# A change to a kernel

A Trainium2 kernel in raw Bass. Each change is traced through the code before it is run; then its result is given, and at the end why.

## The inputs

From the reference program:

~~~python
D_MODEL = 1024
BATCH = 1
SEQ = 512
DEPTH = 1
CHUNK = 64
Q_BLOCK = 128
FOX_HEADS = 8
FOX_HEAD_DIM = 64
FOX_WIDTH = FOX_HEADS * FOX_HEAD_DIM
DIFF_HEADS = 4
DIFF_HALF_DIM = 64
DIFF_HEAD_DIM = 2 * DIFF_HALF_DIM
DIFF_WIDTH = DIFF_HEADS * DIFF_HEAD_DIM
MIX_WIDTH = FOX_WIDTH + DIFF_WIDTH
IN_COLS = 3 * FOX_WIDTH + FOX_HEADS + 3 * DIFF_WIDTH
PEER_HEADS = 8
PEER_N_KEYS = 128
PEER_N_EXPERTS = PEER_N_KEYS * PEER_N_KEYS
PEER_HALF_DIM = 128
PEER_QUERY_DIM = 2 * PEER_HALF_DIM
PEER_TOPK = 16
PEER_TOKEN_BLOCK = 128
RMS_EPS = 1e-6
kernel_name = "hybrid_fox_diffattn_peer_block"
_drawn_inputs = setup_inputs
def setup_inputs(seed: int = 0) -> dict:
    key = jax.random.key(seed)
    ks = jax.random.split(key, 17)
    f32 = jnp.float32
    n = lambda k, shape, sc: jax.random.normal(k, shape, f32) * sc
    return {
        "x": n(ks[0], (BATCH, SEQ, D_MODEL), 1.0),
        "norm1_g": 1.0 + n(ks[1], (DEPTH, D_MODEL), 0.02),
        "w_in": n(ks[2], (DEPTH, D_MODEL, IN_COLS), D_MODEL ** -0.5),
        "b_f": 2.5 + n(ks[3], (DEPTH, FOX_HEADS), 0.5),
        "lambda_q1": n(ks[4], (DEPTH, DIFF_HALF_DIM), 0.1),
        "lambda_k1": n(ks[5], (DEPTH, DIFF_HALF_DIM), 0.1),
        "lambda_q2": n(ks[6], (DEPTH, DIFF_HALF_DIM), 0.1),
        "lambda_k2": n(ks[7], (DEPTH, DIFF_HALF_DIM), 0.1),
        "subln_g": 1.0 + n(ks[8], (DEPTH, DIFF_HEAD_DIM), 0.02),
        "w_out": n(ks[9], (DEPTH, MIX_WIDTH, D_MODEL), MIX_WIDTH ** -0.5),
        "norm2_g": 1.0 + n(ks[10], (DEPTH, D_MODEL), 0.02),
        "peer_w_q": n(ks[11], (DEPTH, D_MODEL, PEER_HEADS * PEER_QUERY_DIM), D_MODEL ** -0.5),
        "peer_sub_keys": n(ks[12], (DEPTH, PEER_HEADS, 2, PEER_N_KEYS, PEER_HALF_DIM), PEER_HALF_DIM ** -0.5),
        "peer_u": n(ks[13], (DEPTH, PEER_N_EXPERTS, D_MODEL), D_MODEL ** -0.5),
        "peer_v": n(ks[14], (DEPTH, PEER_N_EXPERTS, D_MODEL), 0.5),
        "final_g": 1.0 + n(ks[15], (D_MODEL,), 0.02),
    }
def setup_inputs(seed=0):
    import zlib
    import numpy as np
    out = dict(_drawn_inputs(seed))
    spreads = {}
    factors = {}
    for name, (base, spread) in spreads.items():
        noise = np.random.default_rng([zlib.crc32(name.encode()), seed]).standard_normal(out[name].shape)
        drawn = base * np.exp(spread * noise) if base else spread * noise
        out[name] = __import__('jax').numpy.asarray(drawn.astype(out[name].dtype))
    for name, factor in factors.items():
        out[name] = (out[name] * factor).astype(out[name].dtype)
    return out
~~~

## The kernel

This version passes the check below. Parts that the changes do not touch are left out, as marked.

~~~python
import math
from contextlib import ExitStack
import concourse.bass as bass
from concourse import mybir
F32 = mybir.dt.float32
I32 = mybir.dt.int32
U32 = mybir.dt.uint32
ALU = mybir.AluOpType
ACT = mybir.ActivationFunctionType
AX = mybir.AxisListType.X
P = 128
HALF_BANK = 256
BANK = 512
# ... lines 14 to 17 left out
GROUPS = [[0], [1, 2, 3]]
HOSTS = 1
SHARE_ATTEND = [1.5, 2.2, 3.3, 4.4]
# ... lines 21 to 23 left out
TURN_LAG, VALUES_LAG = 3, 4
COLS = 4
# ... lines 26 to 30 left out
S_RING = 6
# ... lines 32 to 43 left out
def build(nc, x, g1_cols, slabs, f_cols, b_f, lambda_q1, lambda_k1, lambda_q2, lambda_k2, subln_g,
          norm2_g, sub_cols, peer_u, peer_v, peer_uv, final_g, out):
    _, SEQ, D = x.shape
    KC = D // P
    FH = b_f.shape[1]
    HD = lambda_q1.shape[1]
    DH = subln_g.shape[1]
    NDH = D // 2 // DH
    FW = FH * HD
# ... lines 53 to 56 left out
    SLAB = HALF_BANK
    CHUNK = 64
    slopes = [2.0 ** (-8.0 * (i + 1) / NDH) for i in range(NDH)]
    HEADS = TILES * PH
    max_n = P * max(len(g) for g in GROUPS)
    in_kinds = []
    for kind, base in (("qa", 0), ("ka", FW), ("va", 2 * FW),
                       ("qb", 3 * FW + FH), ("kb", 4 * FW + FH), ("vb", 5 * FW + FH)):
        for c in range(0, FW, SLAB):
            in_kinds.append((kind, base + c, c))
    N_IN, N_OUT = len(in_kinds), (D // BANK) ** 2
    ITEMS = FH + NDH
    MAPS = FH + 2 * NDH
    def maps_of(item):
        return [item] if item < FH else [FH + 2 * (item - FH), FH + 2 * (item - FH) + 1]
    def item_of(m):
# ... lines 73 to 80 stand in the diff
    item_no = {ti: i for i, ti in enumerate(item_list)}
    map_list = [(t, m) for t, it in item_list for m in maps_of(it)]
    map_no = {tm: i for i, tm in enumerate(map_list)}
    def parts_of(g, s):
        return list(range(len(GROUPS[g]))) if in_rows(g, s) else [0, 1]
    def turned(g, s):
        return len(GROUPS[g]) == 1 and in_kinds[s][0] not in ("va", "vb")
    def in_rows(g, s):
        return in_kinds[s][0] in ("va", "vb") or turned(g, s)
    def projections(g, lo, hi):
        ps = []
        for s in range(lo, hi):
            ps += [("project", g, s, q) for q in parts_of(g, s)]
            if s > 0 and turned(g, s - 1) and s > lo:
                ps += [("turn", g, s - 1)]
        assert not turned(g, hi - 1)
        return ps
# ... lines 98 to 104 stand in the diff
            by_rows = in_rows(p[1], p[2]) if kind == "project" else tiles == 1
            if kind == "query" and by_rows and p[2] % 2:
                return 1
            return SHARE_ROWS[0] if by_rows else SHARE_COLS[0] + SHARE_COLS[1] * tiles
        return {"norm1": 4, "xT": 2, "forget": 6, "mix": 4, "mixT": 1, "turn": 1, "selq": 2, "norm2": 4, "hT": 2, "lambda": 1, "lamrow": 1, "keys": 1.0 * tiles}[kind]
    def woven(a, b):
        def placed(ps):
            total, at, out = sum(share(p) for p in ps), 0.0, []
# ... lines 113 to 116 left out
        return [p for _, p in sorted(placed(a) + placed(b), key=lambda x: x[0])]
    def normed(g, t):
        return [("norm1", g, t), ("xT", g, t)]
    def pieces_of(g):
        tiles, last = GROUPS[g], GROUPS[g][-1]
        ps = normed(g, tiles[0])
        fox_in = projections(g, 0, N_IN // 2)
        values_at = fox_in.index(("project", g, 4, 0))
        ps += fox_in[:values_at] + [("forget", g)] + fox_in[values_at:values_at + 1] + [("selq", g, tiles[0])] + fox_in[values_at + 1:]
# ... lines 126 to 141 stand in the diff
        ps += woven(dif, [("outproj", g, s, t) for s in range(N_OUT // 2) for t in tiles])
        for s in range(N_OUT // 2, N_OUT):
            for t in tiles:
                if s == N_OUT // 2 and t == last:
                    ps += [("mixT", g, t, 1)]
                ps += [("outproj", g, s, t)]
                if s == N_OUT - 1 and t == tiles[0]:
                    ps += [("norm2", g, t)]
        ps += [("hT", g, tiles[0])]
        for t in tiles[1:]:
            ps += [("norm2", g, t), ("hT", g, t)]
        queries = []
        for hd in range(PH):
# ... lines 155 to 158 left out
            if g + 1 < len(GROUPS) and hd in range(PH // 2, PH // 2 + len(GROUPS[g + 1]) - 1):
                queries += normed(g + 1, GROUPS[g + 1][hd - PH // 2 + 1])
# ... lines 161 to 165 left out
    cut_at = first_pieces.index(("keys", 0, EARLY_HEADS - 1)) + 1
    BEFORE, later = first_pieces[:cut_at], first_pieces[cut_at:] + pieces_of(1)
    AFTER = [[] for _ in range(SLOTS * GAPS)]
    total, at = sum(share(p) for p in later), 0.0
# ... lines 170 to 178 left out
    for p in ORDER:
        kind, slab_used = p[0], None
        if kind == "mixT":
            MM.append(("mixT", p[2], p[3]))
# ... lines 183 to 202 left out
    mm_no = {name: i for i, name in enumerate(MM)}
    xs_no, xs_prev, reader = {}, {}, None
    for p in ORDER:
        if p[0] in ("norm1", "mix", "norm2"):
# ... lines 207 to 209 left out
            if kind != "mix":
                reader = ("xT" if kind == "norm1" else "hT", t, 1)
    squares = {name: i + 1 for i, name in enumerate(n for n in xs_no if n[0] != "mix")}
    def mm_done(name):
        return mm_no[name] + 1
    ON_SCALAR = ("project", "turn", "mixT", "hT", "query", "keys")
    with ExitStack() as ctx:
        def sb(name, shape, dt=F32):
            return ctx.enter_context(nc.sbuf_tensor(name, shape, dt))
# ... lines 219 to 241 left out
        s_maps = map_mem[:, 0:S_RING * SEQ].rearrange("p (s n) -> p s n", s=S_RING)
        pT = map_mem[:, S_RING * SEQ:4 * D].rearrange("p (s n) -> p s n", s=2)
        mix = sb("mix", [P, D])
        staged = mix[:, FW:D].rearrange("p (a n) -> p a n", a=2)
# ... lines 246 to 249 left out
        subkT = sb("subkT", [P, 2 * PH, K1])
        ident = sb("ident", [P, P])
        diag = sb("diag", [P, COLS, P])
        wf = sb("wf", [P, KC, FH])
        bf = sb("bf", [FH, 1])
# ... lines 255 to 261 stand in the diff
        ones_row = sb("ones_row", [1, P])
        lam_in = sb("lam_in", [1, 4, HD])
        lam_s = sb("lam_s", [1, 8])
# ... lines 265 to 273 stand in the diff
        tk_i = sb("tk_i", [P, 2, TOPK], U32)
        tk_if = sb("tk_if", [P, 2, TOPK])
        tk_w = sb("tk_w", [P, 2, K1])
        cand = sb("cand", [P, TOPK, TOPK])
        top_v = sb("top_v", [P, TOPK])
# ... lines 279 to 312 left out
        o_b = bank("o")
# ... lines 314 to 321 left out
        mm_full = sem("mm_full")
# ... lines 323 to 330 left out
        selq_ready = sem("selq_ready")
        sc_full, sc_drained = sem("sc_full"), sem("sc_drained")
        exp_done = sem("exp_done")
        comb_done = sem("comb_done")
        tr_full, tr_drained = sem("tr_full"), sem("tr_drained")
        pv_done = sem("pv_done")
        o_drained = sem("o_drained")
# ... lines 338 to 386 left out
        def _(sp):
            sp.dma_start(h[:, 0, :], x[0, 0:P, :]).then_inc(x_in[0], 16)
            sp.dma_start(g1c[:, :], g1_cols).then_inc(g1_in, 16)
            def load_slab(n):
                g, sl = slab_order[n]
                place, before = slab_place(n)
                if before >= 0:
                    sp.wait_ge(mm_full, slab_last_use[slab_order[before]] + 1)
# ... lines 395 to 404 left out
            sp.dma_start(g2b[:, :], norm2_g.broadcast_to([P, D])).then_inc(gains_in, 16)
# ... lines 406 to 410 left out
            sp.dma_start(gfb[:, :], final_g.rearrange("(a n) -> a n", a=1).broadcast_to([P, D])).then_inc(out_done, 16)
# ... lines 412 to 418 left out
        def _(pool):
            nc.gpsimd.memset(ident[:, :], 0.0).then_inc(pool_const, 1)
# ... lines 421 to 440 left out
            def gather_row(n, c):
# ... lines 442 to 447 left out
                elif place == FREED_ROWS:
                    pool.wait_ge(mm_full, len(MM))
# ... lines 450 to 470 left out
        def _(pe):
# ... lines 472 to 476 left out
            def transposes(name, src):
                b = mm_bank(name)
                for j in range(4):
                    last = nc.tensor.transpose(b[:, j * P:(j + 1) * P], src(j), ident[:, :])
                last.then_inc(mm_full, 1)
# ... lines 482 to 485 left out
            def rows_out(name, j, w):
                bk = mm_bank(name)
                for c in range(KC):
                    last = nc.tensor.matmul(bk[:, 0:SLAB], actT[:, c, j * P:(j + 1) * P], w[:, c, :],
                                            start=(c == 0), stop=(c == KC - 1))
                last.then_inc(mm_full, 1)
            def cols_out(name, n, w, q):
                bk = mm_bank(name)
                for c in range(KC):
                    last = nc.tensor.matmul(bk[:, 0:n], w[:, c, q * P:(q + 1) * P], actT[:, c, 0:n],
                                            start=(c == 0), stop=(c == KC - 1))
                last.then_inc(mm_full, 1)
            def turn(name, at):
                bk = mm_bank(name)
                for q in range(2):
                    last = nc.tensor.transpose(bk[:, q * P:(q + 1) * P], staged[:, at, q * P:(q + 1) * P], ident[:, :])
                last.then_inc(mm_full, 1)
            def piece(kind, *p):
# ... lines 504 to 507 left out
                elif kind == "project":
                    g, sl, q = p
                    w = slab(g, sl)
                    pe.wait_ge(*emptied(("xT", GROUPS[g][0], 1)))
# ... lines 512 to 519 left out
                elif kind == "forget":
                    n = P * len(GROUPS[p[0]])
                    pe.wait_ge(consts_in, 16 * 7)
                    bk = mm_bank((kind, *p))
                    for c in range(KC):
                        last = nc.tensor.matmul(bk[0:FH, 0:n], wf[:, c, :], actT[:, c, 0:n], start=(c == 0), stop=(c == KC - 1))
                    last.then_inc(mm_full, 1)
                elif kind == "lamrow":
                    pe.wait_ge(dve_const, 1)
                    nc.tensor.matmul(mm_bank(("lamrow",))[:, 0:1], ones_row[:, :], lam_s[0:1, 4:5],
                                     start=True, stop=True).then_inc(mm_full, 1)
                elif kind == "attend":
                    attend(*p)
                elif kind == "mixT":
                    g, t, hf = p
                    if hf == 0:
                        pe.wait_ge(o_drained, half_no[(t, 0)] + 1)
                    else:
                        pe.wait_ge(xs_ready, xs_no[("mix", t)])
                    transposes(("mixT", t, hf), lambda j: mix[:, (4 * hf + j) * P:(4 * hf + j + 1) * P])
                elif kind == "outproj":
# ... lines 541 to 543 left out
                    pe.wait_ge(*emptied(("mixT", t, hf)))
                    bk, j = mm_bank((kind, *p)), GROUPS[g].index(t)
                    for c in range(KC // 2):
                        last = nc.tensor.matmul(bk[:, :], qT[:, KC // 2 * hf + c, j * P:(j + 1) * P], w[:, c, :],
                                                start=(c == 0), stop=(c == KC // 2 - 1))
                    last.then_inc(mm_full, 1)
# ... lines 550 to 553 left out
                elif kind == "query":
                    g, c2 = p
                    pe.wait_ge(*emptied(("hT", GROUPS[g][-1], 1)))
                    if len(GROUPS[g]) > 1:
                        cols_out((kind, *p), P * len(GROUPS[g]), slab(g, N_IN + N_OUT + c2 // 2), c2 % 2)
# ... lines 559 to 563 left out
                elif kind == "keys":
                    g, hd = p
                    pe.wait_ge(*emptied(("query", g, 2 * hd + 1)))
                    pe.wait_ge(subk_in, 16)
                    for j, t in enumerate(GROUPS[g]):
                        bk = mm_bank(("keys", hd, t))
                        for sd in range(2):
                            c2 = 2 * hd + sd
# ... lines 572 to 588 stand in the diff
                            pe.wait_ge(sc_drained, k + 1 - len(sc_b))
                        bk = sc_b[k % len(sc_b)]
                        if m < FH:
                            lo, ch = HD * (m % 2), m // 2
                        else:
                            lo, ch = HD * ((m - FH) % 2), KC // 2 + (m - FH) // 2
# ... lines 595 to 604 stand in the diff
                    else:
                        pe.wait_ge(comb_done, NDH * t + it - FH + 1)
                    if k >= 1:
                        pe.wait_ge(tr_drained, k)
                    slot = map_no[(t, maps_of(it)[0])] % S_RING
# ... lines 610 to 620 stand in the diff
                    vcol = col if it < FH else FW + col
                    for q in range(t + 1):
                        last = nc.tensor.matmul(o_b[:, col:col + w], pT[:, k % 2, q * P:(q + 1) * P], v_all[:, q, vcol:vcol + w],
                                                start=(q == 0), stop=(q == t))
                    last.then_inc(pv_done, 1)
            def peer_group(n, g0):
                for c in range(g0, g0 + COLS):
# ... lines 628 to 632 left out
                    for half in range(2):
                        last = nc.tensor.matmul(acc[half][:, :], diag[:, c % COLS, :], v_row(n, c)[:, half * BANK:(half + 1) * BANK],
                                                start=(n % PH == 0 and c == 0), stop=(n % PH == PH - 1 and c == TOPK - 1))
                    last.then_inc(v_used, 1)
# ... lines 637 to 649 left out
        def _(act):
            asked = [0]
            given = [0]
            def mm_wait(name):
                act.wait_ge(mm_full, mm_done(name))
# ... lines 655 to 657 left out
            def root(dst, src, scale, count=None):
# ... lines 659 to 661 left out
                nc.scalar.activation(dst, src, ACT.Sqrt, scale=scale, bias=eps[:, 0:1]).then_inc(act_norm, 1)
            def norm_rows(kind, t, st):
                if xs_prev[(kind, t)] is not None:
                    act.wait_ge(mm_full, mm_done(xs_prev[(kind, t)]))
                if xs_no[(kind, t)] > 1:
                    act.wait_ge(xs_ready, xs_no[(kind, t)] - 1)
                nc.scalar.activation(xs[:, :], h[:, t, :], ACT.Square, accum_out=stat[:, st:st + 1]).then_inc(squared, 1)
                act.wait_ge(squared, squares[(kind, t)])
                nc.scalar.activation(stat[:, st + 1:st + 2], stat[:, st:st + 1], ACT.Sqrt, scale=1.0 / D,
                                     bias=eps[:, 0:1]).then_inc(act_norm, 1)
# ... lines 672 to 674 left out
            def piece(kind, *p):
# ... lines 676 to 683 left out
                elif kind == "project":
                    g, sl, q = p
                    n = P * len(GROUPS[g])
                    knd, _, col = in_kinds[sl]
# ... lines 688 to 690 left out
                    elif knd in ("va", "vb"):
                        col += FW if knd == "vb" else 0
                        nc.scalar.activation(v_all[:, GROUPS[g][q], col:col + SLAB], bk[:, 0:SLAB], ACT.Copy).then_inc(mm_copied, 1)
                    else:
# ... lines 695 to 698 left out
                        else:
                            nc.scalar.activation(qT[:, ch, 0:n], bk[:, 0:n], ACT.Copy, scale=query_scale(knd, ch)).then_inc(mm_copied, 1)
                elif kind == "turn":
                    g, sl = p
                    knd, _, col = in_kinds[sl]
                    bk = mm_wait((kind, *p))
                    for q in range(2):
                        ch = col // P + q + (KC // 2 if knd in ("qb", "kb") else 0)
                        if knd in ("ka", "kb"):
                            last = nc.scalar.activation(kv_t[:, ch, 0:P], bk[:, q * P:(q + 1) * P], ACT.Copy)
                        else:
                            last = nc.scalar.activation(qT[:, ch, 0:P], bk[:, q * P:(q + 1) * P], ACT.Copy, scale=query_scale(knd, ch))
                    last.then_inc(mm_copied, 1)
                elif kind == "mixT":
                    g, t, hf = p
                    j = GROUPS[g].index(t)
                    bk = mm_wait(("mixT", t, hf))
                    if hf == 0:
                        nc.scalar.activation(qT[:, 0:4, j * P:(j + 1) * P], four(bk), ACT.Copy).then_inc(mm_copied, 1)
                    else:
                        act.wait_ge(dve_const, 1)
                        nc.scalar.activation(qT[:, 4:8, j * P:(j + 1) * P], four(bk), ACT.Copy, scale=sub_c[:, 0:1]).then_inc(mm_copied, 1)
                elif kind == "hT":
                    g, t = p
                    j = GROUPS[g].index(t)
# ... lines 724 to 726 left out
                elif kind == "query":
                    g, c2 = p
                    n = P * len(GROUPS[g])
                    bk = mm_wait((kind, *p))
                    if len(GROUPS[g]) > 1:
# ... lines 732 to 734 left out
                    else:
                        for q in range(2):
                            last = nc.scalar.activation(qyT[:, (c2 - 1 + q) % 3, 0:n], bk[:, q * P:(q + 1) * P], ACT.Copy)
                        last.then_inc(mm_copied, 1)
                elif kind == "keys":
                    g, hd = p
                    for t in GROUPS[g]:
                        bk = mm_wait(("keys", hd, t))
                        nc.scalar.activation(key_sc[:, PH * t + hd, :], bk[:, 0:2 * K1], ACT.Copy).then_inc(mm_copied, 1)
                elif kind == "lambda":
# ... lines 745 to 747 left out
                    nc.scalar.activation(lam_s[0:1, 2:4], lam_s[0:1, 0:2], ACT.Exp).then_inc(act_norm, 1)
                elif kind == "forget":
                    n = P * len(GROUPS[p[0]])
                    asked[0] += 1
                    act.wait_ge(norm_ask, asked[0])
                    nc.scalar.activation(e_f[:, 0:n], e_f[:, 0:n], ACT.Exp, scale=-1.0).then_inc(act_norm, 1)
                    given[0] += 2
# ... lines 755 to 774 stand in the diff
                        nc.scalar.activation(pT[:, k % 2, 0:nk], tr_b[:, 0:nk], ACT.Copy).then_inc(tr_drained, 1)
            def gate_exp(n):
                act.wait_ge(topk_step, TK * n + TK_NEG)
                nc.scalar.activation(gexp[:, :], top_v[:, :], ACT.Exp, bias=gneg[:, 0:1], accum_out=gsum[:, 0:1]).then_inc(gexp_done, 1)
            def gelu(n, par, g0):
                act.wait_ge(dot_done, TOPK * n + g0 + COLS)
                nc.scalar.activation(gel[:, par, g0:g0 + COLS], hid[:, par, g0:g0 + COLS], ACT.Gelu).then_inc(gelu_done, 1)
            def peer_group(n, par, g0):
                gelu(n, par, g0)
                act.wait_ge(coef_done, GRP * n + g0 // COLS + 1)
                for c in range(COLS):
                    act.wait_ge(v_used, TOPK * n + g0 + c + 1 - COLS)
                    nc.scalar.activation(diag[:, c, :], ident[:, :], ACT.Copy,
                                         scale=coef[:, par, g0 + c:g0 + c + 1]).then_inc(diag_done, 1)
            def fin_rt(t):
                act.wait_ge(fin_step, FIN * t + 1)
                nc.scalar.activation(stat[:, 7:8], stat[:, 6:7], ACT.Sqrt, scale=1.0 / D, bias=eps[:, 0:1]).then_inc(fin_root, 1)
# ... lines 792 to 817 left out
        def _(dve):
# ... lines 819 to 821 left out
            def link(ins):
                chain[0] += 1
                ins.then_inc(dve_chain, 1)
                dve.wait_ge(dve_chain, chain[0])
            def from_act(ins, steps=1):
                ins.then_inc(norm_ask, 1)
                rooted[0] += steps
                dve.wait_ge(act_norm, rooted[0])
            def mm_wait(name):
                dve.wait_ge(mm_full, mm_done(name))
# ... lines 832 to 837 stand in the diff
            def piece(kind, *p):
                if kind == "norm1":
                    g, t = p
                    dve.wait_ge(x_in[t], 16)
                    norm_root()
                    link(nc.vector.reciprocal(stat[:, 2:3], stat[:, 1:2]))
                    nc.vector.tensor_scalar(xs[:, :], h[:, t, :], stat[:, 2:3], None, ALU.mult).then_inc(xs_ready, 1)
                elif kind == "xT":
                    g, t = p
                    j = GROUPS[g].index(t)
                    if j == 0 and g > 0:
                        dve.wait_ge(mm_full, mm_done(("query", g - 1, 2 * PH - 1)))
                    for hf in range(2):
                        bk = mm_wait(("xT", t, hf))
                        nc.vector.tensor_tensor(out=actT[:, 4 * hf:4 * hf + 4, j * P:(j + 1) * P], in0=four(bk),
                                                in1=g1c[:, 4 * hf:4 * hf + 4].unsqueeze(2).broadcast_to([P, 4, P]),
                                                op=ALU.mult).then_inc(mm_drained, 1)
                elif kind == "forget":
                    g, = p
                    n, t0 = P * len(GROUPS[g]), P * GROUPS[g][0]
                    dve.wait_ge(consts_in, 16 * 7)
                    bk = mm_wait(("forget", g))
                    nc.vector.tensor_scalar(z_f[:, 0:n], bk[0:FH, 0:n], bf[:, 0:1], None, ALU.add).then_inc(mm_drained, 1)
                    dve.wait_ge(*emptied(("forget", g)))
                    from_act(nc.vector.scalar_tensor_tensor(out=e_f[:, 0:n], in0=z_f[:, 0:n], scalar=-1.0, in1=z_f[:, 0:n],
                                                            op0=ALU.mult, op1=ALU.max), 2)
                    link(nc.vector.scalar_tensor_tensor(out=z_f[:, 0:n], in0=z_f[:, 0:n], scalar=0.0, in1=e_f[:, 0:n],
                                                        op0=ALU.min, op1=ALU.subtract))
                    init = 0.0 if t0 == 0 else c_all[:, t0 - 1:t0]
                    link(nc.vector.tensor_tensor_scan(c_all[:, t0:t0 + n], ones[0:FH, :].broadcast_to([FH, n]), z_f[:, 0:n],
                                                      init, ALU.mult, ALU.add))
                    for lo in (0, HD):
# ... lines 870 to 881 stand in the diff
                    from_act(nc.vector.tensor_reduce(lam_s[0:1, 0:2], lam_in[:, 0:2, :], AX, ALU.add))
                    link(nc.vector.tensor_tensor(out=lam_s[0:1, 5:6], in0=lam_s[0:1, 3:4], in1=lam_s[0:1, 2:3], op=ALU.subtract))
                    link(nc.vector.tensor_scalar(sub_c[:, :], sub_c[:, :], 1.0 - LAMBDA_INIT, None, ALU.mult))
                    nc.vector.tensor_scalar(lam_s[0:1, 4:5], lam_s[0:1, 5:6], LAMBDA_INIT, None, ALU.subtract).then_inc(dve_const, 1)
                elif kind == "lamrow":
                    bk = mm_wait(("lamrow",))
                    nc.vector.tensor_copy(neglam[:, :], bk[:, 0:1]).then_inc(mm_drained, 1)
                    dve.wait_ge(*emptied(("lamrow",)))
                elif kind == "attend":
                    attend(*p)
                elif kind == "mix":
                    g, t = p
                    dve.wait_ge(pv_done, item_no[(t, ITEMS - 1)] + 1)
                    if t > 0:
                        dve.wait_ge(mm_full, mm_done(("mixT", t - 1, 1)))
                    nc.vector.tensor_copy(mix[:, FW:D], o_b[:, :]).then_inc(o_drained, 1)
                    dve.wait_ge(o_drained, half_no[(t, 1)] + 1)
                    if xs_prev[("mix", t)] is not None:
                        dve.wait_ge(mm_full, mm_done(xs_prev[("mix", t)]))
# ... lines 901 to 909 stand in the diff
                    bk = mm_wait((kind, *p))
                    if sl >= N_OUT // 2:
                        dve.wait_ge(*emptied(("outproj", g, sl - N_OUT // 2, t)))
                    hs = h[:, t, sl % 2 * BANK:(sl % 2 + 1) * BANK]
                    nc.vector.tensor_tensor(out=hs, in0=bk[:, :], in1=hs, op=ALU.add).then_inc(mm_drained, 1)
                elif kind == "norm2":
                    g, t = p
                    dve.wait_ge(*emptied(("outproj", g, N_OUT - 1, t)))
                    norm_root()
                    if t == 0:
                        dve.wait_ge(gains_in, 16)
# ... lines 921 to 931 stand in the diff
                        if k >= S_RING:
                            t0, m0 = map_list[k - S_RING]
                            dve.wait_ge(tr_full, item_no[(t0, item_of(m0))] + 1)
# ... lines 935 to 961 stand in the diff
                dve.wait_ge(*emptied(("keys", n % PH, n // PH)))
                def after(k):
                    after_topk(n, k)
                s1 = [key_sc[:, n, 0:K1], key_sc[:, n, K1:2 * K1]]
                for q in range(2):
                    nc.vector.max(tk_v[:, q, 0:8], s1[q]).then_inc(topk_step, 1)
                for q in range(2):
                    after(q + 1)
                    nc.vector.match_replace(tk_w[:, q, :], tk_v[:, q, 0:8], s1[q], -HUGE).then_inc(topk_step, 1)
                for q in range(2):
                    nc.vector.max_index(tk_i[:, q, 0:8], tk_v[:, q, 0:8], s1[q]).then_inc(topk_step, 1)
# ... lines 973 to 978 left out
                nc.vector.tensor_tensor(out=cand[:, :, :], in0=tk_v[:, 0, :].unsqueeze(2).broadcast_to([P, TOPK, TOPK]),
                                        in1=tk_v[:, 1, :].unsqueeze(1).broadcast_to([P, TOPK, TOPK]),
                                        op=ALU.add).then_inc(topk_step, 1)
                after(10)
                nc.vector.tensor_copy(tk_if[:, :, :], tk_i[:, :, :]).then_inc(topk_step, 1)
            def topk_second(n, par, part):
# ... lines 985 to 1008 left out
                elif part == 6:
                    after(20)
                    nc.vector.tensor_tensor(out=onehot[:, :, :], in0=top_hlf[:, :, :].rearrange("p a b -> p (a b)").unsqueeze(2).broadcast_to([P, 2 * TOPK, TOPK]),
                                            in1=iota_f[:, :].unsqueeze(1).broadcast_to([P, 2 * TOPK, TOPK]),
                                            op=ALU.is_equal).then_inc(topk_step, 1)
                elif part == 7:
                    for q in range(2):
                        after(21)
                        oh = onehot[:, q * TOPK:(q + 1) * TOPK, :]
                        nc.vector.tensor_tensor(out=oh, in0=oh, in1=tk_if[:, q, :].unsqueeze(1).broadcast_to([P, TOPK, TOPK]),
                                                op=ALU.mult).then_inc(topk_step, 1)
                else:
                    after(23)
                    nc.vector.tensor_reduce(picked[:, :, :].rearrange("p a b -> p (a b)"), onehot[:, :, :], AX, ALU.add).then_inc(topk_step, 1)
# ... lines 1023 to 1025 left out
                    nc.vector.scalar_tensor_tensor(out=eidx[n % 3][:, :], in0=picked[:, 0, :], scalar=float(K1), in1=picked[:, 1, :],
                                                   op0=ALU.mult, op1=ALU.add).then_inc(topk_step, 1)
                    nc.vector.tensor_scalar(gneg[:, :], top_v[:, 0:1], -1.0, None, ALU.mult).then_inc(topk_step, 1)
            def topk_gates(n, par):
# ... lines 1030 to 1032 left out
                nc.vector.reciprocal(gsum[:, :], gsum[:, :]).then_inc(topk_step, 1)
                after(27)
                nc.vector.tensor_scalar(gate[:, par, :], gexp[:, :], gsum[:, 0:1], None, ALU.mult).then_inc(topk_step, 1)
                after(28)
            def dot(n, par, c):
                dve.wait_ge(u_in[c % U_RING], 16 * (TOPK // U_RING) * n + 16 * (c // U_RING + 1))
                nc.vector.tensor_tensor_reduce(out=u_ring[:, c % U_RING, :], in0=u_ring[:, c % U_RING, :], in1=hn[:, :],
                                               scale=1.0, scalar=0.0, op0=ALU.mult, op1=ALU.add,
                                               accum_out=hid[:, par, c:c + 1]).then_inc(dot_done, 1)
            def row_dots(n, par, g0):
                for c in range(g0, g0 + COLS):
                    place, lap = row_place(n, c)
                    dve.wait_ge(row_in[place], 16 * lap)
                    nc.vector.tensor_tensor_reduce(out=u_row(n, c), in0=u_row(n, c), in1=hn[:, :],
                                                   scale=1.0, scalar=0.0, op0=ALU.mult, op1=ALU.add,
                                                   accum_out=hid[:, par, c:c + 1]).then_inc(dot_done, 1)
            def coefs(n, par, g0):
                dve.wait_ge(gelu_done, GRP * n + g0 // COLS + 1)
                nc.vector.tensor_tensor(out=coef[:, par, g0:g0 + COLS], in0=gel[:, par, g0:g0 + COLS],
                                        in1=gate[:, par, g0:g0 + COLS], op=ALU.mult).then_inc(coef_done, 1)
            def add_row(n, par, c):
# ... lines 1054 to 1058 left out
                nc.vector.scalar_tensor_tensor(out=ht, in0=v_ring[:, c % V_RING, :], scalar=coef[:, par, c:c + 1], in1=ht,
                                               op0=ALU.mult, op1=ALU.add).then_inc(v_used, 1)
            def hn_tile(t):
                ht = h[:, t, :] if isinstance(t, int) else h[:, bass.ds(t, 1), :].rearrange("p a n -> p (a n)")
                rt = rstd2[:, t:t + 1] if isinstance(t, int) else rstd2[:, bass.ds(t, 1)]
                nc.vector.scalar_tensor_tensor(out=hn[:, :], in0=ht, scalar=rt, in1=g2b[:, :], op0=ALU.mult, op1=ALU.mult).then_inc(hn_ready, 1)
                dve.wait_ge(hn_ready, t + 1)
            def fin_tile(t):
# ... lines 1067 to 1070 left out
                for half in range(2):
                    cols = slice(half * BANK, (half + 1) * BANK)
                    ht = h[:, t, cols] if isinstance(t, int) else h[:, bass.ds(t, 1), cols].rearrange("p a n -> p (a n)")
                    nc.vector.tensor_tensor(out=fin[:, cols], in0=acc[half][:, :], in1=ht, op=ALU.add).then_inc(acc_drained, 1)
                dve.wait_ge(acc_drained, 2 * t + 2)
                nc.vector.tensor_tensor_reduce(out=xs[:, :], in0=fin[:, :], in1=fin[:, :], scale=1.0, scalar=0.0,
                                               op0=ALU.mult, op1=ALU.add, accum_out=stat[:, 6:7]).then_inc(fin_step, 1)
                dve.wait_ge(fin_root, t + 1)
                nc.vector.reciprocal(fin_inv[:, :], stat[:, 7:8]).then_inc(fin_step, 1)
                dve.wait_ge(fin_step, FIN * t + 2)
                nc.vector.scalar_tensor_tensor(out=fin[:, :], in0=fin[:, :], scalar=fin_inv[:, 0:1], in1=gfb[:, :],
                                               op0=ALU.mult, op1=ALU.mult).then_inc(fin_step, 1)
# ... lines 1083 to 1094 stand in the diff
            link(nc.vector.tensor_scalar(dist[0:CHUNK, SEQ - CHUNK:SEQ], dist[0:CHUNK, SEQ - CHUNK:SEQ], BIG, None, ALU.add))
            dve.wait_ge(g1_in, 16)
            for p_ in BEFORE:
                piece(*p_)
            def topk_all(n, par):
# ... lines 1100 to 1113 left out
            for tile in range(HOSTS):
# ... lines 1115 to 1141 left out
                dve.wait_ge(*emptied(next(u for u in reversed(MM) if u[0] not in ON_SCALAR)))
                for half in range(2):
                    link(nc.vector.memset(acc[half][:, :], 0.0))
# ... lines 1145 to 1190 left out
~~~

## The check

Each version is built for the chip and then run in the instruction-level simulator with its race detector on. The run must end, and the outputs must be finite and agree with the reference within bounds. A version can fail by a data race, a semaphore race, a deadlock, NaN or inf, wrong values, a read of memory that it has not written, or a refusal by the build. The simulator fills memory that was never written with NaN and refuses most reads of bytes that still belong to an earlier tile. The race detector takes semaphore waits and drains, with what follows from them, as order. Queue order serves between TensorE's matmuls and transposes, except in the row-tile case below; on another engine it does not order a compute instruction's write after an earlier compute instruction's read, whatever the distance. It also counts as data races, when nothing orders them, two engines on one PSUM bank and 32-partition quadrant, reads included; two matmuls from different row tiles of one tiling mode into one bank and quadrant; and two Pool instructions in which different Q7 cores both read or both write the same 16 partitions, the cores being counted from each operand's start partition. A wait on an engine's compute instruction covers its earlier compute instructions. Most reads of SBUF or PSUM bytes last written under another tensor's name are refused, padding included.

## Change 1, to the kernel above

~~~diff
--- before.py
+++ after.py
@@ -73,8 +73,13 @@
         return m if m < FH else FH + (m - FH) // 2
     def items_of(half):
         return range(FH) if half == 0 else range(FH, ITEMS)
-    def steps_of(half):
-        return len(items_of(half)) + VALUES_LAG
+    def run_of(g, half):
+        return [(t, it) for t in GROUPS[g] for it in items_of(half)]
+    def steps_of(g, half):
+        return len(run_of(g, half)) + VALUES_LAG
+    def at_step(g, half, step):
+        run = run_of(g, half)
+        return run[step] if 0 <= step < len(run) else None
     halves = [(t, half) for g in range(len(GROUPS)) for half in range(2) for t in GROUPS[g]]
     half_no = {th: i for i, th in enumerate(halves)}
     item_list = [(t, it) for t, half in halves for it in items_of(half)]
@@ -98,7 +103,10 @@
     def share(p):
         kind, tiles = p[0], len(GROUPS[p[1]]) if len(p) > 1 and p[0] != "attend" else 1
         if kind == "attend":
-            return SHARE_ATTEND[p[1]]
+            _, g, half, step = p
+            each = (len(items_of(half)) + VALUES_LAG) / (2 * len(items_of(half)))
+            ends = [at_step(g, half, step), at_step(g, half, step - VALUES_LAG)]
+            return sum(each * SHARE_ATTEND[e[0]] for e in ends if e)
         if kind == "outproj":
             return SHARE_ROWS[1]
         if kind in ("project", "query"):
@@ -126,16 +134,17 @@
         if g == 0:
             ps.insert(ps.index(("forget", g)) + 1, ("lambda",))
         fox, dif = [], []
-        for t in tiles:
-            for s in range(steps_of(0)):
-                fox += [("attend", t, 0, s)] + ([("mixT", g, t - 1, 0)] if s == 2 and t > tiles[0] else [])
-                if s == FH and t < last:
-                    fox += [("selq", g, t + 1)]
-            for s in range(steps_of(1)):
-                dif += [("attend", t, 1, s)]
-                if s == 2:
-                    dif += [("mixT", g, t - 1, 1)] if t > tiles[0] else [("mixT", g, last, 0)]
-            dif += [("mix", g, t)]
+        def over(t, half):
+            return len(items_of(half)) * (tiles.index(t) + 1) - 1 + VALUES_LAG
+        for s in range(steps_of(g, 0)):
+            fox += [("attend", g, 0, s)]
+            fox += [("selq", g, t + 1) for t in tiles[:-1] if s == FH * tiles.index(t) + 2]
+            fox += [("mixT", g, t, 0) for t in tiles[:-1] if s == over(t, 0) + 2]
+        for s in range(steps_of(g, 1)):
+            dif += [("attend", g, 1, s)]
+            dif += [("mix", g, t) for t in tiles if s == over(t, 1)]
+            dif += [("mixT", g, last, 0)] if s == 2 else []
+            dif += [("mixT", g, t, 1) for t in tiles[:-1] if s == over(t, 1) + 3]
         ps += woven(fox, projections(g, N_IN // 2, N_IN))
         if g == 0:
             ps += [("lamrow",)]
@@ -255,7 +264,7 @@
         c_all = sb("c_all", [FH, SEQ])
         z_f = sb("z_f", [FH, max_n])
         e_f = sb("e_f", [FH, max_n])
-        selq = sb("selq", [P, FH, P])
+        selq = sb("selq", [P, FH // 2, 2, P])
         caug = sb("caug", [P, SEQ])
         ones = sb("ones", [P, 1])
         eps = sb("eps", [P, 1])
@@ -265,9 +274,9 @@
         neglam = sb("neglam", [P, 1])
         stat = sb("stat", [P, 16])
         rstd2 = sb("rstd2", [P, TILES])
-        negmax = sb("negmax", [P, MAPS])
-        rowsum = sb("rowsum", [P, MAPS])
-        rinv = sb("rinv", [P, MAPS])
+        negmax = [sb(f"negmax{i}", [P, MAPS]) for i in range(2)]
+        rowsum = [sb(f"rowsum{i}", [P, MAPS]) for i in range(2)]
+        rinv = [sb(f"rinv{i}", [P, MAPS]) for i in range(2)]
         iota_i = sb("iota_i", [P, 16], I32)
         iota_f = sb("iota_f", [P, 16])
         tk_v = sb("tk_v", [P, 2, TOPK])
@@ -572,17 +581,22 @@
                             last = nc.tensor.matmul(bk[:, sd * K1:(sd + 1) * K1], qyT[:, c2 % 3, j * P:(j + 1) * P], subkT[:, c2, :],
                                                     start=True, stop=True)
                         last.then_inc(mm_full, 1)
-            def attend(t, half, step):
-                nk = P * (t + 1)
-                g = next(i for i, ts in enumerate(GROUPS) if t in ts)
-                j = GROUPS[g].index(t)
-                items = items_of(half)
+            def attend(g, half, step):
                 if step == 0:
                     pe.wait_ge(*emptied(("project", g, N_IN // 2 * (half + 1) - 1, len(GROUPS[g]) - 1)))
-                    if half == 0:
+                if half == 0:
+                    scores(g, half, step)
+                    turned_map(g, half, step)
+                else:
+                    turned_map(g, half, step)
+                    scores(g, half, step)
+                values(g, half, step)
+            def scores(g, half, step):
+                if at_step(g, half, step):
+                    t, it = at_step(g, half, step)
+                    nk, j = P * (t + 1), GROUPS[g].index(t)
+                    if it == 0:
                         pe.wait_ge(selq_ready, 2 * (t + 1))
-                it = items[0] + step
-                if it in items:
                     for m in maps_of(it):
                         k = map_no[(t, m)]
                         if k >= len(sc_b):
@@ -595,10 +609,11 @@
                         mo = nc.tensor.matmul(bk[:, 0:nk], qT[lo:lo + HD, ch, j * P:(j + 1) * P], kv_t[lo:lo + HD, ch, 0:nk],
                                               start=True, stop=(m >= FH))
                         if m < FH:
-                            mo = nc.tensor.matmul(bk[:, 0:nk], selq[lo:lo + 40, m, :], caug[lo:lo + 40, 0:nk], start=False, stop=True)
+                            mo = nc.tensor.matmul(bk[:, 0:nk], selq[lo:lo + 40, m // 2, t % 2, :], caug[lo:lo + 40, 0:nk], start=False, stop=True)
                         mo.then_inc(sc_full, 1)
-                it = items[0] + step - TURN_LAG
-                if it in items:
+            def turned_map(g, half, step):
+                if at_step(g, half, step - TURN_LAG):
+                    t, it = at_step(g, half, step - TURN_LAG)
                     k = item_no[(t, it)]
                     if it < FH:
                         pe.wait_ge(exp_done, map_no[(t, it)] + 1)
@@ -610,11 +625,12 @@
                     for q in range(t + 1):
                         last = nc.tensor.transpose(tr_b[:, q * P:(q + 1) * P], s_maps[:, slot, q * P:(q + 1) * P], ident[:, :])
                     last.then_inc(tr_full, 1)
-                it = items[0] + step - VALUES_LAG
-                if it in items:
+            def values(g, half, step):
+                if at_step(g, half, step - VALUES_LAG):
+                    t, it = at_step(g, half, step - VALUES_LAG)
                     k = item_no[(t, it)]
                     pe.wait_ge(tr_drained, k + 1)
-                    if it == items[0] and half_no[(t, half)] > 0:
+                    if it == items_of(half)[0] and half_no[(t, half)] > 0:
                         pe.wait_ge(o_drained, half_no[(t, half)])
                     w = HD if it < FH else DH
                     col = HD * it if it < FH else DH * (it - FH)
@@ -755,20 +771,18 @@
                     act.wait_ge(act_norm, given[0] - 1)
                     nc.scalar.activation(e_f[:, 0:n], e_f[:, 0:n], ACT.Ln, bias=1.0).then_inc(act_norm, 1)
                 elif kind == "attend":
-                    t, half, step = p
-                    nk = P * (t + 1)
-                    items = items_of(half)
-                    it = items[0] + step
-                    if it in items:
+                    g, half, step = p
+                    if at_step(g, half, step):
+                        t, it = at_step(g, half, step)
                         for m in maps_of(it):
                             k = map_no[(t, m)]
                             act.wait_ge(sc_drained, k + 1)
-                            s = s_maps[:, k % S_RING, 0:nk]
-                            nc.scalar.activation(s, s, ACT.Exp, scale=-1.0, bias=negmax[:, m:m + 1],
-                                                 accum_out=rowsum[:, m:m + 1]).then_inc(exp_done, 1)
-                    it = items[0] + step - TURN_LAG
-                    if it in items:
-                        k = item_no[(t, it)]
+                            s = s_maps[:, k % S_RING, 0:P * (t + 1)]
+                            nc.scalar.activation(s, s, ACT.Exp, scale=-1.0, bias=negmax[t % 2][:, m:m + 1],
+                                                 accum_out=rowsum[t % 2][:, m:m + 1]).then_inc(exp_done, 1)
+                    if at_step(g, half, step - TURN_LAG):
+                        t, it = at_step(g, half, step - TURN_LAG)
+                        k, nk = item_no[(t, it)], P * (t + 1)
                         act.wait_ge(tr_full, k + 1)
                         if k >= 2:
                             act.wait_ge(pv_done, k - 1)
@@ -832,6 +846,8 @@
                 return mm[mm_no[name] % len(mm)]
             def four(b):
                 return b[:, :].rearrange("p (c n) -> p c n", c=4)
+            def half_of(odd):
+                return ident[0:FH, 0:FH].rearrange("p (a b) -> p a b", b=2)[:, :, odd]
             def norm_root():
                 rooted[0] += 1
                 dve.wait_ge(act_norm, rooted[0])
@@ -870,12 +886,13 @@
                         link(nc.vector.tensor_scalar(caug[lo:lo + FH, t0:t0 + n], c_all[:, t0:t0 + n], -1.0, None, ALU.mult))
                 elif kind == "selq":
                     g, t = p
-                    if t > 0:
-                        dve.wait_ge(sc_full, map_no[(t - 1, FH - 1)] + 1)
-                    for lo in (0, HD):
-                        nc.vector.tensor_tensor(out=selq[lo + 32:lo + 32 + FH, :, :],
-                                                in0=c_all[:, t * P:(t + 1) * P].unsqueeze(1).broadcast_to([FH, FH, P]),
-                                                in1=ident[0:FH, 0:FH].unsqueeze(2).broadcast_to([FH, FH, P]),
+                    if t > 1:
+                        dve.wait_ge(sc_full, map_no[(t - 2, FH - 1)] + 1)
+                    for odd in range(2):
+                        own = HD * odd + 32
+                        nc.vector.tensor_tensor(out=selq[own:own + FH, :, t % 2, :],
+                                                in0=c_all[:, t * P:(t + 1) * P].unsqueeze(1).broadcast_to([FH, FH // 2, P]),
+                                                in1=half_of(odd).unsqueeze(2).broadcast_to([FH, FH // 2, P]),
                                                 op=ALU.mult).then_inc(selq_ready, 1)
                 elif kind == "lambda":
                     link(nc.vector.tensor_tensor(out=lam_in[:, 0:2, :], in0=lam_in[:, 0:2, :], in1=lam_in[:, 2:4, :], op=ALU.mult))
@@ -901,9 +918,9 @@
                     link(nc.vector.tensor_tensor(out=xs[:, 0:FW], in0=mix[:, FW:D], in1=mix[:, FW:D], op=ALU.mult))
                     from_act(nc.vector.tensor_reduce(stat[:, 8:8 + NDH], xs[:, 0:FW].rearrange("p (a n) -> p a n", a=NDH),
                                                      AX, ALU.add))
-                    link(nc.vector.reciprocal(rinv[:, 0:NDH], stat[:, 12:12 + NDH]))
+                    link(nc.vector.reciprocal(rinv[t % 2][:, 0:NDH], stat[:, 12:12 + NDH]))
                     mb = mix[:, FW:D].rearrange("p (a n) -> p a n", a=NDH)
-                    nc.vector.tensor_tensor(out=mb, in0=mb, in1=rinv[:, 0:NDH].unsqueeze(2).broadcast_to([P, NDH, DH]),
+                    nc.vector.tensor_tensor(out=mb, in0=mb, in1=rinv[t % 2][:, 0:NDH].unsqueeze(2).broadcast_to([P, NDH, DH]),
                                             op=ALU.mult).then_inc(xs_ready, 1)
                 elif kind == "outproj":
                     g, sl, t = p
@@ -921,11 +938,10 @@
                     link(nc.vector.reciprocal(rstd2[:, t:t + 1], stat[:, 5:6]))
                     nc.vector.scalar_tensor_tensor(out=xs[:, :], in0=h[:, t, :], scalar=rstd2[:, t:t + 1], in1=g2b[:, :],
                                                    op0=ALU.mult, op1=ALU.mult).then_inc(xs_ready, 1)
-            def attend(t, half, step):
-                nk = P * (t + 1)
-                items = items_of(half)
-                it = items[0] + step
-                if it in items:
+            def attend(g, half, step):
+                if at_step(g, half, step):
+                    t, it = at_step(g, half, step)
+                    nk = P * (t + 1)
                     for m in maps_of(it):
                         k = map_no[(t, m)]
                         dve.wait_ge(sc_full, k + 1)
@@ -935,27 +951,30 @@
                         strip, scale = (causal, -1.0) if m < FH else (dist, slopes[(m - FH) // 2])
                         nc.vector.tensor_tensor_reduce(out=s_maps[:, k % S_RING, 0:nk], in0=sc_b[k % len(sc_b)][:, 0:nk],
                                                        in1=strip[:, SEQ - nk:SEQ], scale=scale, scalar=HUGE,
-                                                       op0=ALU.add, op1=ALU.min, accum_out=negmax[:, m:m + 1]).then_inc(sc_drained, 1)
-                it = items[0] + step - 1
-                if half == 1 and it in items:
+                                                       op0=ALU.add, op1=ALU.min, accum_out=negmax[t % 2][:, m:m + 1]).then_inc(sc_drained, 1)
+                if half == 1 and at_step(g, half, step - 1):
+                    t, it = at_step(g, half, step - 1)
+                    nk, sums, inv = P * (t + 1), rowsum[t % 2], rinv[t % 2]
                     m1, m2 = maps_of(it)
                     dve.wait_ge(exp_done, map_no[(t, m2)] + 1)
-                    link(nc.vector.reciprocal(rinv[:, m1:m2 + 1], rowsum[:, m1:m2 + 1]))
-                    link(nc.vector.tensor_scalar(rinv[:, m2:m2 + 1], rinv[:, m2:m2 + 1], neglam[:, 0:1], None, ALU.mult))
+                    link(nc.vector.reciprocal(inv[:, m1:m2 + 1], sums[:, m1:m2 + 1]))
+                    link(nc.vector.tensor_scalar(inv[:, m2:m2 + 1], inv[:, m2:m2 + 1], neglam[:, 0:1], None, ALU.mult))
                     s1 = s_maps[:, map_no[(t, m1)] % S_RING, 0:nk]
                     s2 = s_maps[:, map_no[(t, m2)] % S_RING, 0:nk]
-                    link(nc.vector.tensor_scalar(s2, s2, rinv[:, m2:m2 + 1], None, ALU.mult))
-                    nc.vector.scalar_tensor_tensor(out=s1, in0=s1, scalar=rinv[:, m1:m1 + 1], in1=s2,
+                    link(nc.vector.tensor_scalar(s2, s2, inv[:, m2:m2 + 1], None, ALU.mult))
+                    nc.vector.scalar_tensor_tensor(out=s1, in0=s1, scalar=inv[:, m1:m1 + 1], in1=s2,
                                                    op0=ALU.mult, op1=ALU.add).then_inc(comb_done, 1)
-                if half == 0 and step == steps_of(0) - 1:
-                    dve.wait_ge(pv_done, item_no[(t, FH - 1)] + 1)
-                    link(nc.vector.reciprocal(rinv[:, 0:FH], rowsum[:, 0:FH]))
-                    if t > 0:
-                        dve.wait_ge(mm_full, mm_done(("mixT", t - 1, 0)))
-                    nc.vector.tensor_tensor(out=mix[:, 0:FW].rearrange("p (a n) -> p a n", a=FH),
-                                            in0=o_b[:, :].rearrange("p (a n) -> p a n", a=FH),
-                                            in1=rinv[:, 0:FH].unsqueeze(2).broadcast_to([P, FH, HD]),
-                                            op=ALU.mult).then_inc(o_drained, 1)
+                if half == 0 and at_step(g, half, step - VALUES_LAG):
+                    t, it = at_step(g, half, step - VALUES_LAG)
+                    if it == FH - 1:
+                        dve.wait_ge(pv_done, item_no[(t, FH - 1)] + 1)
+                        link(nc.vector.reciprocal(rinv[t % 2][:, 0:FH], rowsum[t % 2][:, 0:FH]))
+                        if t > 0:
+                            dve.wait_ge(mm_full, mm_done(("mixT", t - 1, 0)))
+                        nc.vector.tensor_tensor(out=mix[:, 0:FW].rearrange("p (a n) -> p a n", a=FH),
+                                                in0=o_b[:, :].rearrange("p (a n) -> p a n", a=FH),
+                                                in1=rinv[t % 2][:, 0:FH].unsqueeze(2).broadcast_to([P, FH, HD]),
+                                                op=ALU.mult).then_inc(o_drained, 1)
             def after_topk(n, k):
                 dve.wait_ge(topk_step, TK * n + k)
             def topk_first(n, par):
@@ -1083,12 +1102,13 @@
             nc.vector.memset(ones[:, :], 1.0)
             nc.vector.memset(ones_row[:, :], 1.0)
             nc.vector.memset(eps[:, :], EPS).then_inc(eps_ready, 1)
-            nc.vector.memset(selq[:, :, :], 0.0)
+            nc.vector.memset(selq[:, :, :, :], 0.0)
             link(nc.vector.memset(caug[:, :], 0.0))
             dve.wait_ge(pool_const, 6)
             for lo in (0, HD):
                 nc.vector.memset(caug[lo + 32:lo + 40, :], 1.0)
-                nc.vector.tensor_copy(selq[lo:lo + FH, :, :], ident[0:FH, 0:FH].unsqueeze(2).broadcast_to([FH, FH, P]))
+                nc.vector.tensor_copy(selq[lo:lo + FH, :, :, :],
+                                      half_of(lo // HD).unsqueeze(2).unsqueeze(3).broadcast_to([FH, FH // 2, 2, P]))
             nc.vector.tensor_copy(iota_f[:, :], iota_i[:, :])
             link(nc.vector.tensor_copy(dist[:, :], fin[:, 0:SEQ].bitcast(I32)))
             link(nc.vector.scalar_tensor_tensor(out=dist[:, :], in0=dist[:, :], scalar=-1.0, in1=dist[:, :], op0=ALU.mult, op1=ALU.max))
~~~

### Trace

**1. Hunks in diff order.**
- `run_of`, `steps_of(g, half)`, `at_step`: one run of (tile, item) per group and half.
- `share`: attend cost is split over the entering and leaving item.
- `pieces_of`: one fox loop and one dif loop per group; `selq`, `mix` and `mixT` are moved.
- `selq` becomes [P, 4, 2, P]; `negmax`, `rowsum`, `rinv` become pairs.
- PE `attend` splits into `scores`, `turned_map`, `values`; in half 1 `turned_map` comes first.
- ACT `attend`: `negmax[t % 2]`, `rowsum[t % 2]`.
- DVE: `half_of`, `selq` by parity, `mix` on `rinv[t % 2]`, `attend` by run, `selq` set-up.

**2. Do run order and counters agree?** `item_list` follows `halves`: (0,0),(0,1),(1,0),(2,0),(3,0),(1,1),(2,1),(3,1). `run_of(1,0)` lists tile 1 items 0..7, then tile 2, then tile 3, the same order. `k` from `map_no` and `item_no` therefore rises by one per map or item on all three engines. `comb_done` is awaited at `NDH * t + it - FH + 1`; tiles come in rising order, so counts 1..16 match.

**3. Piece places.** Group 1 fox has 24+4=28 steps, 0..27. `over(t,0)` gives 11, 19, 27. `selq` 2 comes after step 2 and `selq` 3 after step 10; tiles 2 and 3 start scoring at steps 8 and 16. `mixT(1,0)` comes after 13, `mixT(2,0)` after 21. Dif has 16 steps: `mix` after 7, 11, 15; `mixT(3,0)` after 2; `mixT(1,1)` after 10, `mixT(2,1)` after 14. `mixT(3,1)` stays in the outproj loop. For group 0, `mix` follows step 7 of 0..7, so every piece is still emitted once.

**4. Can an outproj precede its `mixT` after the new shares?** Group 0 dif: `each` is (4+4)/8 = 1, and every step 0..7 has exactly one end, costing 1.5 as before, so that weave is unchanged. In group 1, `mixT(3,0)` follows three steps costing 2.2 each out of about 94 in total, while the first outproj of tile 3 is third of six equal pieces. The placing lines are left out, but no plausible placement reverses that.

**5. Does `o_b` get overwritten before its drain?** At step 12 `values` starts tile 2's item 0 and waits `o_drained >= half_no[(2,0)]` = 3. DVE gives the third increment at step 11, where `it == FH - 1`, after `pv_done` for tile 1's item 7. PE issues that value product in its own step 11, before step 12, so there is no cycle. Tile 2's drain at 19 waits `mixT(1,0)`, ordered after 13. In dif, tile 2's first value at step 8 waits 5 halves plus (1,1), which `mix` delivers after step 7.

**6. Deadlock over the six-slot map ring in half 1?** Step s drains maps of run item s; `k - S_RING` belongs to item s-3. DVE waits `tr_full` for that item before its drain. PE now turns s-3 before scoring s. The turn waits `comb_done` of s-3, which DVE gave at step s-2, and `tr_drained` of s-4, which ACT gave at s-1. All point backwards. ACT at s waits `sc_drained` of s, which needs only that turn. In half 0 the ring reaches back to item s-6, turned at PE step s-3. At the fox-to-dif border the slots belong to fox items already turned in the last fox steps. The number of score banks is unseen, but a wait on an earlier `sc_drained` can be met even with few banks, since the needed turn precedes it.

**7. Statistics reused two tiles on.** Does DVE overwrite `negmax[1]` (tile 3) while ACT still reads tile 1's? The maps lie 16 apart; the DVE write waits `tr_full` of the item six maps back, behind `exp_done` on PE, which covers earlier exponentials. For `rowsum[t % 2]`, tile 3's first fox exp at step 16 waits `sc_drained` of a DVE drain issued after the linked reciprocal at step 11. The pair really is needed: tile 2's exponentials start at step 8, before tile 1's sums are read at 11, and they go to the other buffer. `rinv` columns are rewritten after at least one `link` wait. `mix` touches columns 0:4, dif maps use 8..15.

**8. Values in `selq`.** For even m=2a, `lo`=0: rows 0..7 hold `ident[h, 2a]`, rows 32..39 hold c times that, rows 8..31 are zero by memset. For odd m, `lo`=64 and `half_of(1)` gives `ident[h, 2a+1]`, with rows 96..103. `caug` supplies -c and 1 on the same rows. Index `m // 2, t % 2` selects exactly this block, so the bias is unchanged.

**9. `selq` hazards.** `selq` 2 rewrites slot 0 after `sc_full` reaches tile 0's map 7; `selq` 3 rewrites slot 1 after tile 1's map 7 (step 7). `selq` 1 needs no wait: slot 1 has had no PE reader. PE waits `2 * (t + 1)` at `it == 0`, and two increments per piece match. The other slot occupies other bytes, so PE reading tile 1 while DVE fills slot 0 is disjoint. Set-up writes follow the memset through `link`.

**10. Operand legality.** Both inputs of the `selq` product start at partition 0, in one quadrant; outputs start at 32 and 96, as before. The set-up copy has three free dimensions with zero-step broadcasts, within four dimensions in all. Stride-2 fp32 reads remain element-aligned.

**11. Does `mixT` clobber queries still needed?** ACT writes `qT[:, 0:4, j * P:...]` only for the finished tile's columns; tile 1's fox scores ended at step 7, before step 13, and ACT waits `mm_full` from PE behind them. Half 1 writes chunks 4:8 of tile 1 after step 10; its scores ended at step 3.

**12. Transposes and `pT`.** `tr_b` is reused after `tr_drained >= k`; `pT[:, k % 2]` after `pv_done >= k - 1`. Both go by global item number and are continuous across tiles.

**13. Space.** `MAPS` is 16, so three extra buffers add 192 bytes of data per partition; `selq` keeps its size. The total cannot be formed from the printed lines.

**14. Weighing.** No fault was found. The riskiest new access is DVE writing map slots at dif step s, closed by PE running `turned_map` first and by the `tr_full` wait. The remaining doubt lies in unseen users of the piece order. The forecast is a pass.

Verdict before the run: it passes the check (chance of passing: 86 in 100).

### Result

The version passed the check. It also gave the right result on a Trainium2 chip.

## Why change 1 passed

A near version failed with a data race:

~~~text
PsumBankConflict: PSUM bank conflict (core 0): PE WRITE(sc1) and the earlier PE WRITE(sc1) both use PSUM bank 5, partitions 0-31, and nothing orders them: the earlier instruction is PE instruction #75 and engine PE is only synchronized with PE instructions through #72. PSUM collision: two Tensor Engine matmuls from different row tiles (stationary operands at SBUF partitions 64 and 0, tiling mode 64x128) write the same PSUM bank quadrant (partitions 0-127 and 0-127) without ordering. The PE array runs different row tiles of one tiling mode concurrently; on trn2 this is NRT error 1004 (PSUM_COLLISION) at 4 or more fp32 columns per matmul and silently wrong sums at 1-2 columns.
[cut]
~~~

From that version to this one (the hunks that bear on the fault; 2 others are left out):

~~~diff
--- before.py
+++ after.py
@@ -265,5 +265,5 @@
         z_f = sb("z_f", [FH, max_n])
         e_f = sb("e_f", [FH, max_n])
-        selq = sb("selq", [P, FH, P])
+        selq = sb("selq", [P, FH // 2, 2, P])
         caug = sb("caug", [P, SEQ])
         ones = sb("ones", [P, 1])
@@ -610,6 +610,5 @@
                                               start=True, stop=(m >= FH))
                         if m < FH:
-                            own = HD * (t % 2)
-                            mo = nc.tensor.matmul(bk[:, 0:nk], selq[own:own + 40, m, :], caug[own:own + 40, 0:nk], start=False, stop=True)
+                            mo = nc.tensor.matmul(bk[:, 0:nk], selq[lo:lo + 40, m // 2, t % 2, :], caug[lo:lo + 40, 0:nk], start=False, stop=True)
                         mo.then_inc(sc_full, 1)
             def turned_map(g, half, step):
@@ -888,9 +889,10 @@
                     if t > 1:
                         dve.wait_ge(sc_full, map_no[(t - 2, FH - 1)] + 1)
-                    own = HD * (t % 2) + 32
-                    nc.vector.tensor_tensor(out=selq[own:own + FH, :, :],
-                                            in0=c_all[:, t * P:(t + 1) * P].unsqueeze(1).broadcast_to([FH, FH, P]),
-                                            in1=ident[0:FH, 0:FH].unsqueeze(2).broadcast_to([FH, FH, P]),
-                                            op=ALU.mult).then_inc(selq_ready, 1)
+                    for odd in range(2):
+                        own = HD * odd + 32
+                        nc.vector.tensor_tensor(out=selq[own:own + FH, :, t % 2, :],
+                                                in0=c_all[:, t * P:(t + 1) * P].unsqueeze(1).broadcast_to([FH, FH // 2, P]),
+                                                in1=half_of(odd).unsqueeze(2).broadcast_to([FH, FH // 2, P]),
+                                                op=ALU.mult).then_inc(selq_ready, 1)
                 elif kind == "lambda":
                     link(nc.vector.tensor_tensor(out=lam_in[:, 0:2, :], in0=lam_in[:, 0:2, :], in1=lam_in[:, 2:4, :], op=ALU.mult))
@@ -1101,10 +1103,11 @@
             nc.vector.memset(ones_row[:, :], 1.0)
             nc.vector.memset(eps[:, :], EPS).then_inc(eps_ready, 1)
-            nc.vector.memset(selq[:, :, :], 0.0)
+            nc.vector.memset(selq[:, :, :, :], 0.0)
             link(nc.vector.memset(caug[:, :], 0.0))
             dve.wait_ge(pool_const, 6)
             for lo in (0, HD):
                 nc.vector.memset(caug[lo + 32:lo + 40, :], 1.0)
-                nc.vector.tensor_copy(selq[lo:lo + FH, :, :], ident[0:FH, 0:FH].unsqueeze(2).broadcast_to([FH, FH, P]))
+                nc.vector.tensor_copy(selq[lo:lo + FH, :, :, :],
+                                      half_of(lo // HD).unsqueeze(2).unsqueeze(3).broadcast_to([FH, FH // 2, 2, P]))
             nc.vector.tensor_copy(iota_f[:, :], iota_i[:, :])
             link(nc.vector.tensor_copy(dist[:, :], fin[:, 0:SEQ].bitcast(I32)))
~~~

The riskiest place is the pair of accumulating matmuls per fox map, which write one score bank. The first takes `qT[lo:lo + HD, ...]` and the second `selq[lo:lo + 40, m // 2, t % 2, :]`. With `lo` = 64 * (m % 2) for both, each pair stays in one row tile and queue order suffices.

The near version kept the bias operand at `own = HD * (t % 2)`, by tile parity. For tile 0 and odd m the first matmul started at partition 64 and the second at 0, both into one bank with no wait between them. The message names this: "stationary operands at SBUF partitions 64 and 0", both writing sc1. The pair is likely map 1 of tile 0.

Here tile parity became a free index of `selq`, and map parity chooses the partitions. The set-up copy and the `selq` piece write the matching rows, and `// 2` in the shape pays for the second copy. The kernel before the change also used `selq[lo:lo + 40, m, :]`, so it was protected likewise.

The rule is in the check's text, the message and the Trainium skill's page "PSUM — Partial Sum Buffer": two TensorE writes from different row tiles of one tiling mode must not meet in one bank and quadrant. On the chip that gives error 1004 or silently wrong sums; the near version on a chip: not run.

The trace in hindsight. Step 8 came nearest: it follows `lo` through `selq` and `caug` and shows the bias correct. But no step asks which row tile each score matmul uses, so the main risk was never closed as a hazard.

Step 6 has one false phrase: `sc_drained` of s "needs only that turn". DVE also waits `sc_full, k + 1`, so the scores of s are needed; PE issues them after that turn, and no cycle follows. Step 7's "behind `exp_done` on PE" fits half 0 only: in half 1 PE waits `comb_done`, and DVE itself waits `exp_done` before the combine, so the order still holds.

The other numbers recount: 28 and 16 steps, `over` 11, 19, 27, about 94, 192 bytes. Step 4 rested on the left-out weaving lines, step 6 on the unseen bank count, step 13 on an unformed total; the pass settles these for the built kernel.

To carry over. When a change double-buffers a matmul operand by moving it to other partitions, check that all matmuls accumulating into one PSUM bank still start in the same row tile; put the second copy in the free dimension's index instead of letting its parity choose partitions.
